# A change to a kernel

A Trainium2 kernel in raw Bass. Each change is traced through the code before it is run; then its result is given, and at the end why.

## The inputs

From the reference program:

~~~python
D_MODEL = 1024
BATCH = 1
SEQ = 256
DEPTH = 2
N_MIXERS = 2
N_A_LAYERS = (DEPTH + 1) // 2
N_B_LAYERS = DEPTH // 2
EPS = 1e-6
D_FF = ((8 * D_MODEL // 3 + 127) // 128) * 128
A_DK = 128
A_DV = 128
A_HEADS = D_MODEL // A_DK
A_CONV = 4
A_CHUNK = 64
B_HD = 64
B_HEADS = D_MODEL // B_HD
B_KV_HEADS = 4
B_WINDOW = 128
B_BLOCK = 128
DEPTH_2 = 1
HEAD_DIM = 64
ATTN_Q_HEADS = D_MODEL // (2 * HEAD_DIM)
ATTN_KV_HEADS = ATTN_Q_HEADS // 4
ATTN_GROUP = ATTN_Q_HEADS // ATTN_KV_HEADS
ATTN_WIDTH = ATTN_Q_HEADS * HEAD_DIM
KV_WIDTH = ATTN_KV_HEADS * HEAD_DIM
WINDOW = 128
BLOCK = 128
ROPE_THETA = 500000.0
ROT_DIM = HEAD_DIM // 4
RWKV_HEADS = D_MODEL // (2 * HEAD_DIM)
RWKV_WIDTH = RWKV_HEADS * HEAD_DIM
DECAY_RANK = 64
ICLR_RANK = 64
GATE_RANK = 128
N_BRANCH = 2
D_FF_2 = 4 * D_MODEL
PLE_DIM = 256
NORM_EPS = 1e-6
GN_EPS = 64e-5
O_Q = 0
O_K = O_Q + ATTN_WIDTH
O_V = O_K + KV_WIDTH
O_RWKV = O_V + KV_WIDTH
O_GATE = O_RWKV + RWKV_COLS
_drawn_inputs = setup_inputs
def setup_inputs(seed=0):
    out = dict(first_inputs(seed))
    for name, value in second_inputs(seed + 1).items():
        if name != "x":
            out[name + "_2"] = value
    return out
def setup_inputs(seed=0):
    import zlib
    import numpy as np
    out = dict(_drawn_inputs(seed))
    spreads = {}
    factors = {'ffn1_norm': 3.741,
     'ffn2_norm': 4.946,
     'a_out_norm': 4.998,
     'b_sinks': 8.577,
     'q_norm_2': 8.0,
     'k_norm_2': 8.0,
     'sink_2': 8.0,
     'w2_2': 4.435,
     'k_k_2': 4.038,
     'k_a_2': 3.266,
     'lnx_w_2': 3.857,
     'lnx_b_2': 8.0,
     'norm_ple_2': 26.328,
     'b_b_in': 6.519,
     'b_b_out': 6.877}
    for name, (base, spread) in spreads.items():
        noise = np.random.default_rng([zlib.crc32(name.encode()), seed]).standard_normal(out[name].shape)
        drawn = base * np.exp(spread * noise) if base else spread * noise
        out[name] = __import__('jax').numpy.asarray(drawn.astype(out[name].dtype))
    for name, factor in factors.items():
        out[name] = (out[name] * factor).astype(out[name].dtype)
    return out
~~~

## The kernel

This version passes the check below. Parts that the changes do not touch are left out, as marked.

~~~python
import numpy as np
import concourse.bass as bass
from concourse import mybir
F32 = mybir.dt.float32
F32R = mybir.dt.float32r
U32 = mybir.dt.uint32
ALU = mybir.AluOpType
ACT = mybir.ActivationFunctionType
AX = mybir.AxisListType
P = 128
T = 256
NB = T // P
D = 1024
# ... lines 14 to 22 left out
LEVELS = 7
# ... lines 24 to 40 left out
def constants():
# ... lines 42 to 59 left out
        for half in (0, 8):
# ... lines 61 to 63 left out
    up, upi, lo, loi = p < f, p <= f, p > f, p >= f
# ... lines 65 to 73 left out
    for lv in range(LEVELS - 1):
        b = 1 << lv
        low = (p // (2 * b) == f // (2 * b)) & (p // b % 2 == 1) & (f // b % 2 == 0)
# ... lines 77 to 86 left out
    at = 0
# ... lines 88 to 93 left out
    at = 0
# ... lines 95 to 115 left out
        self.nc, self.at, self.end = nc, at, end
# ... lines 117 to 149 left out
def build(nc, A, out, stop=None):
# ... lines 151 to 198 left out
    ident = constant("ident")
    ones = constant("ones")
    ones_head = constant("ones_head")
    eps_col = cst[:, CONST_AT["tiny"][0]:CONST_AT["tiny"][0] + 1]
    one_col = cst[:, CONST_AT["tiny"][0] + 3:CONST_AT["tiny"][0] + 4]
    D_ps = nc.alloc_psum_tensor("dense_ps", [P, 4, 512], F32)
    M_ps = nc.alloc_psum_tensor("mixer_ps", [P, 4, 512], F32)
# ... lines 206 to 210 left out
    def alone(eng):
        eng.nop().then_inc(sem("passed"), 1)
# ... lines 213 to 286 left out
    GROUPS_A = 2
    NEED_A = ((0, 0), (0, 4))
    HG = HEADS_A // GROUPS_A
# ... lines 290 to 293 left out
    at = m.at
# ... lines 295 to 297 left out
    m.at = at
# ... lines 299 to 304 left out
    at = m.at
    o_hi = m.take("o_hi", [P, 8, T], F32R)
    o_lo = m.take("o_lo", [P, 8, T], F32R)
    after_o, m.at = m.at, at
# ... lines 309 to 311 left out
    m.at = after_o
# ... lines 313 to 325 left out
    def banks(first, n, tensor=None):
        t = M_ps if tensor is None else tensor
        return t[:, first:first + n, :].rearrange("p b (s i) -> p (b s) i", i=P)
# ... lines 329 to 338 left out
    y_mm, y_kept, z_mm = sem("y_mm"), sem("y_kept"), sem("z_mm")
    x_up, inv_up = sem("x_up"), sem("inv_up")
    def blocks(ap, lv, odd):
        return ap.rearrange("p s (k e b) -> p s k e b", e=2, b=1 << lv)[:, :, :, odd, :]
    def merge_mask(name, lv):
        m_ = mask8(name)[:, 64 * lv:64 * lv + 64].rearrange("p (k b) -> p k b", b=1 << lv)
        return m_.unsqueeze(1).to_broadcast((P, 4, 64 >> lv, 1 << lv))
    def quads(pe, bank, half, lhs, rhs):
        for s4 in range(4):
            for q in range(2):
                p_ = slice(64 * q, 64 * q + 64)
                end_ = pe.matmul(bank[p_, P * s4 + 64 * q:P * s4 + 64 * q + 64], lhs(4 * half + s4)[p_, p_],
                                 rhs(4 * half + s4)[p_, p_], start=True, stop=True)
        return end_
    def inverse_pe(pe, nt_of, x, xt, y, ready, batch, last, beside=lambda lv: None):
        low, up = slice(64, P), slice(0, 64)
        for lv in range(LEVELS):
            for half in range(2):
                if lv == 0:
                    for s_, n_ in ready[half]:
                        pe.wait_ge(s_, n_)
                else:
                    pe.wait_ge(x_up, 12 * batch + 2 * (lv - 1) + half + 1)
                if lv < LEVELS - 1:
                    end_ = quads(pe, M_ps[:, half, :], half, nt_of, lambda s_: x[:, s_, :])
                else:
                    for s4 in range(4):
                        end_ = pe.matmul(M_ps[low, half, P * s4:P * s4 + 64], nt_of(4 * half + s4)[up, low],
                                         x[up, 4 * half + s4, up], start=True, stop=True)
                end_.then_inc(y_mm, 1)
            if lv == 0:
                beside(lv)
                continue
            for half in range(2):
                pe.wait_ge(y_kept, 12 * batch + 2 * (lv - 1) + half + 1)
                pe.wait_ge(inv_up, 14 * batch + 2 * (lv - 1) + half + 1)
                if lv < LEVELS - 1:
                    quads(pe, M_ps[:, half, :], half, lambda s_: xt[:, s_, :], lambda s_: y[:, s_, :])
                    end_ = quads(pe, D_ps[:, half, :], half, lambda s_: y[:, s_, :], lambda s_: xt[:, s_, :])
                else:
                    for s4 in range(4):
                        s_ = 4 * half + s4
                        if s4 in range(*last[0]):
                            end_ = pe.matmul(M_ps[low, half, P * s4:P * s4 + 64], xt[low, s_, low], y[low, s_, up],
                                             start=True, stop=True)
                        if s4 in range(*last[1]):
                            end_ = pe.matmul(D_ps[up, half, P * s4 + 64:P * s4 + P], y[low, s_, up], xt[low, s_, low],
                                             start=True, stop=True)
                end_.then_inc(z_mm, 1)
            beside(lv)
    def inverse_act(act, y, batch, beside=lambda lv: None):
        beside(0)
        for lv in range(1, LEVELS):
            for half in range(2):
                act.wait_ge(y_mm, 14 * batch + 2 * lv + half + 1)
                act.activation(y[:, 4 * half:4 * half + 4, :], banks(half, 1), ACT.Copy).then_inc(y_kept, 1)
            beside(lv)
    def inverse_dve(dve, nt_of, x, xt, batch, last, beside=lambda lv: None):
        for lv in range(LEVELS):
            for half in range(2):
                if lv == 0:
                    dve.wait_ge(y_mm, 14 * batch + half + 1)
                else:
                    dve.wait_ge(z_mm, 12 * batch + 2 * (lv - 1) + half + 1)
                alone(dve)
                for i, (out_, name) in enumerate(((x, "merge"), (xt, "merge_t"))):
                    to = out_[:, 4 * half:4 * half + 4, :]
                    if lv == LEVELS - 1:
                        a, b = last[i]
                        if a == b:
                            continue
                        rows_, cols_ = ((slice(64, P), slice(0, 64)), (slice(0, 64), slice(64, P)))[i]
                        data = banks(half, 1, D_ps) if i else banks(half, 1)
                        end_ = dve.tensor_copy(to[rows_, a:b, cols_], data[rows_, a:b, cols_])
                        continue
                    if lv == 0:
# ... lines 415 to 420 stand in the diff
                        end_.then_inc(x_up, 1)
                end_.then_inc(inv_up, 1)
            beside(lv)
    def qkv_tile(part, g, h=0):
        return 8 * part + HG * g + h
    def mixer_a_pe(pe, run_narrow, wide):
# ... lines 427 to 433 left out
        def gate_turned():
            pe.wait_ge(ba_kept, 1)
            for b in range(NB):
                last = pe.transpose(M_ps[:, 0, 16 * b:16 * b + 16], ba_fm[:, P * b:P * b + P], ident[0:16, 0:16])
# ... lines 438 to 443 left out
        def square_sums(g, which, to):
            for k in range(2):
                last = pe.matmul(to[:, k, :], ones,
# ... lines 447 to 456 left out
        def values_turned(g, to):
            for h in range(HG):
                for b in range(NB):
                    last = pe.transpose(to[:, 2 * h + b, :], qkv[:, qkv_tile(2, g, h), P * b:P * b + P], ident)
            last.then_inc(a_turn, 1)
        def keys_turned(g, to):
            for h in range(HG):
                last = pe.transpose(to[:, h, :], qkv[:, qkv_tile(1, g, h), 0:P], ident)
            last.then_inc(a_turn, 1)
        def gram(g, with_q):
            pe.wait_ge(a_norm, 2 * g + 1 + with_q)
            to = banks(2, 2, M_ps if with_q else D_ps)
            for h in range(HG):
                for b in range(NB):
                    b_ = slice(P * b, P * b + P)
                    last = pe.matmul(to[:, 2 * h + b, :], qkv[:, qkv_tile(1, g, h), b_],
                                     qkv[:, qkv_tile(0 if with_q else 1, g, h), b_], start=True, stop=True)
            last.then_inc(a_kq if with_q else a_kk, 1)
        def first_values(g, to):
            for h in range(HG):
                last = pe.matmul(to[:, h, :], SET_A[g]["inv_t"][:, 2 * h, :], SET_A[g]["v_tok"][:, 2 * h, :],
                                 start=True, stop=True)
            last.then_inc(a_v0, 1)
        def states(g, to):
            pe.wait_ge(a_vn0, g + 1)
            pe.wait_ge(a_kdec, g + 1)
            for h in range(HG):
                last = pe.matmul(to[:, h, :], SET_A[g]["k_dec"][:, h, :], v_new[:, 0, h, :], start=True, stop=True)
            last.then_inc(a_s, 1)
        def state_keys(g, to):
            pe.wait_ge(a_state, g + 1)
            for h in range(HG):
                last = pe.matmul(to[:, h, :], qkv[:, qkv_tile(1, g, h), P:T], state[:, h, :], start=True, stop=True)
            last.then_inc(a_ks, 1)
        def second_values(g, to):
            pe.wait_ge(a_rest, g + 1)
            for h in range(HG):
                last = pe.matmul(to[:, h, :], SET_A[g]["inv_t"][:, 2 * h + 1, :], rest[:, h, :], start=True, stop=True)
            last.then_inc(a_v1, 1)
        def outputs(g, to):
            pe.wait_ge(a_vn1, g + 1)
            att_t, q_dec = SET_A[g]["att_t"], SET_A[g]["q_dec"]
            for h in range(HG):
                pe.matmul(to[:, 2 * h, :], v_new[:, 0, h, :], att_t[:, 2 * h, :], start=True, stop=True)
                pe.matmul(to[:, 2 * h + 1, :], v_new[:, 1, h, :], att_t[:, 2 * h + 1, :], start=True, stop=False)
                last = pe.matmul(to[:, 2 * h + 1, :], state[:, h, :], q_dec[:, h, :], start=False, stop=True)
            last.then_inc(a_o, 1)
        def output_sums(g, to):
            pe.wait_ge(a_osq, g + 1)
            for k in range(2):
                last = pe.matmul(to[:, k, :], ones, sq[:, 2 * k:2 * k + 2, :].rearrange("p a t -> p (a t)"),
                                 start=True, stop=True)
            last.then_inc(a_oss, 1)
        def beside_input(c, kt):
# ... lines 511 to 523 left out
            if (c, kt) == (7, 7):
                pe.wait_ge(a_gate[4], 1)
                pe.wait_ge(a_gate[5], 1)
                values_turned(0, banks(0, 2))
# ... lines 528 to 533 left out
        def beside_first(lv):
            if lv == 0:
                keys_turned(0, banks(2, 1, D_ps))
# ... lines 537 to 545 left out
            if lv == 4:
                pe.wait_ge(a_ln, 4)
                values_turned(1, banks(2, 2, D_ps))
        def beside_second(lv):
            if lv == 0:
                keys_turned(1, banks(2, 1, D_ps))
                states(0, banks(3, 1, D_ps))
# ... lines 553 to 562 left out
        def inverse(g, beside):
# ... lines 564 to 566 left out
            for half in range(2):
                pe.wait_ge(inv_up, 14 * g + 13 + half)
# ... lines 569 to 589 left out
    def mixer_a_act(act, link, narrow, splits):
# ... lines 591 to 598 left out
        def conv(c):
# ... lines 600 to 606 left out
            if c == 2:
                act.wait_ge(ba_done, 1)
                act.activation(ba_fm[:, :], M_ps[0:16, 0, 0:T], ACT.Copy).then_inc(ba_kept, 1)
# ... lines 610 to 620 left out
        def roots(g, which):
            act.wait_ge(a_ln, 2 * g + which + 1)
            act.activation(squares_at(g, which), squares_at(g, which), ACT.Exp,
                           scale=-0.5).then_inc(a_rs, 1)
# ... lines 625 to 633 left out
        def z(c):
            act.activation(z_gate[:, 4 * c:4 * c + 4, :], D_ps[:, 2 * ((f0 + c) % 2):2 * ((f0 + c) % 2) + 2, :]
                           .rearrange("p a (k t) -> p (a k) t", t=T), ACT.Copy).then_inc(dense_drained, 1)
# ... lines 637 to 644 left out
        def state_kept(g):
            act.wait_ge(a_s, g + 1)
            act.activation(state[:, :, :], banks((3, 1)[g], 1, (D_ps, M_ps)[g]), ACT.Copy).then_inc(a_state, 1)
# ... lines 648 to 652 left out
        def output_root(g):
# ... lines 654 to 657 left out
            act.activation(r2, M_ps[:, (2, 0)[g]:(4, 2)[g], :].rearrange("p a t -> p (a t)"), ACT.Ln, bias=eps_col,
                           scale=1.0 / P).then_inc(a_oln, 1)
            act.wait_ge(a_oln, g + 1)
            act.activation(r2, r2, ACT.Exp, scale=-0.5).then_inc(a_ors, 1)
# ... lines 662 to 670 left out
        act.activation(gates[:, SOFT, :], gates[:, E_ABS, :], ACT.Ln, bias=one_col).then_inc(a_gate[1], 1)
# ... lines 672 to 711 left out
    def mixer_a_pool(pool):
        pool.wait_ge(ba_turned, 1)
        pool.tensor_copy(SET_A[0]["inv"][:, :, :], over_mid(ident, 8))
        pool.tensor_copy(SET_A[0]["inv_t"][:, :, :], over_mid(ident, 8)).then_inc(a_init, 1)
        pool.wait_ge(piece_used, PIECE_OF["a_out"])
        pool.tensor_copy(SET_A[1]["inv"][:, :, :], over_mid(ident, 8))
        pool.tensor_copy(SET_A[1]["inv_t"][:, :, :], over_mid(ident, 8)).then_inc(a_init, 1)
    def mixer_a_dve(dve, link, narrow, splits, split_act):
# ... lines 720 to 769 left out
        def values_kept(g):
            dve.wait_ge(a_turn, 2 * g + 1)
            data = banks(0, 2) if g == 0 else banks(2, 2, D_ps)
            dve.tensor_copy(SET_A[g]["v_tok"][:, :, :], data).then_inc(a_vtok, 1)
# ... lines 774 to 782 left out
        def attention(g):
            dve.wait_ge(a_kq, g + 1)
            dve.tensor_tensor(SET_A[g]["att_t"][:, :, :], banks(2, 2), dec_t[:, :, :], ALU.mult).then_inc(a_att, 1)
# ... lines 786 to 823 left out
        link(dve.scalar_tensor_tensor(out=gate(G_LOG), in0=gate(SOFT), scalar=-1.0, in1=over_free(small[:, 0:8], 2),
                                      op0=ALU.mult, op1=ALU.mult))
# ... lines 826 to 924 left out
    def att_act_steps(act, groups, small_, buf, base, places):
# ... lines 926 to 934 left out
        def turned_kept(n):
            act.wait_ge(att_turned, base + n + 1)
            keep = slice(0, groups[n]["keys"] // P)
            act.activation(buf["p_t"][:, n % 2, :, keep, :],
                           turn_at(n).rearrange("p b (t k q) -> p (b t) k q", t=2, k=NB)[:, :, keep, :],
                           ACT.Copy).then_inc(att_ptkept, 1)
# ... lines 941 to 988 left out
        half = slice(64 * (t % 2), 64 * (t % 2) + 64)
# ... lines 990 to 1138 left out
    at = m.at
# ... lines 1140 to 1142 left out
    m.at = at
    buf_c = att_buffers(m, "c")
    m.at = at2
    small_r = m.take("small_r", [P, 64])
    at = m.at
# ... lines 1148 to 1155 left out
    masks_c = {"ident": mm.take("ident_c", [P, P], F32R), "band": mm.take("band_c", [P, 2, T], F32R),
               "names": ("band_first", "band_last"), "at": 2}
    m.at = at
    x_r = m.take("x_r", [P, 8, P])
    xt_r = m.take("xt_r", [P, 8, P])
    ly_r = m.take("ly_r", [P, 8, P])
# ... lines 1162 to 1178 left out
    GRAM, X_R, XT_R, AR = (gram_raw, gram), (x_raw, x_r), (xt_raw, xt_r), (ar_raw, ar)
# ... lines 1180 to 1186 left out
    bn = (bn0, bn1)
    def y_n(i):
        return l_dec[:, 0, i, :]
    def y_c(i):
        return l_dec[:, 1, i, :]
    def y_sq(i):
        return a_lr[:, 0, i, :]
    def bonus(i):
        return a_lr[:, 1, i, :]
# ... lines 1196 to 1207 left out
    groups_c = [{"half": s_, "blk": b, "keys": T, "band": b,
                 "slots": (0, 2, 1, 3), "ot": 2 * s_, "sink": 32 + 4 * s_} for b in range(NB) for s_ in range(2)]
# ... lines 1210 to 1222 left out
    r_free, r_dec, r_init = sem("r_free"), sem("r_dec"), sem("r_init")
    r_sqk, r_ssk, r_ssm, r_rk, r_kd, r_pq, r_ex, r_ops = (sem(f"r_{n}") for n in (
        "sqk", "ssk", "ssm", "rk", "kd", "pq", "ex", "ops"))
    r_grm, r_g, r_vturn, r_vtok, r_bkt, r_bktok, r_bonus, r_bv = (sem(f"r_{n}") for n in (
        "gram", "g", "vturn", "vtok", "bkt", "bktok", "bonus", "bv"))
    r_w, r_wk, r_u, r_uk, r_s, r_sk, r_y, r_yk, r_mu, r_yc, r_ysq, r_var, r_rv, r_fin, r_split = (
        sem(f"r_{n}") for n in ("w", "wk", "u", "uk", "s", "sk", "y", "yk", "mu", "yc", "ysq", "var", "rv", "fin",
                                "split"))
# ... lines 1231 to 1236 stand in the diff
        return zs[:, 4 * k + i, :]
    def load_lora(act):
        act.wait_ge(dense_drained, 2 + FILL_OF["in2"])
        act.dma_start(lora[0:64, :, :], A["w2_2"][0].rearrange("d r c -> r d c")).then_inc(lora_loaded, 16)
        act.dma_start(lora[64:128, :, :], A["a2_2"][0].rearrange("d r c -> r d c")).then_inc(lora_loaded, 16)
        act.dma_start(g2w[:, :], A["g2_2"][0]).then_inc(lora_loaded, 16)
    def hybrid_pe(pe, run_narrow, wide):
# ... lines 1244 to 1247 left out
        def five(lhs, rhs):
            for i, (a, b) in enumerate(spans):
                last = pe.matmul(M_ps[:, i, 0:T * (b - a)], lhs, rhs[:, a:b, :].rearrange("p k t -> p (k t)"),
                                 start=True, stop=True)
            return last
        def rates(part, d, to):
            p_ = slice(64 * part, 64 * part + 64)
            for i in range(4):
                last = pe.matmul(to[:, i // 2, T * (i % 2):T * (i % 2) + T], lora[p_, d, P * i:P * i + P],
                                 zs[p_, 12, :], start=True, stop=True)
            last.then_inc(c_lora, 1)
        def norms():
            first = 2 * FOLDED.index(6)
            for which, src in enumerate((sq, sq_w)):
# ... lines 1262 to 1265 left out
        def key_square(i):
# ... lines 1267 to 1269 left out
            pe.matmul((D_ps if i else M_ps)[:, 2, 0:T], ones_head, kk_rs[:, :], start=True,
                      stop=True).then_inc(r_ssk, 1)
        def beside_input(c, kt):
# ... lines 1273 to 1275 left out
            if (c, kt) == (2, 6):
                pe.wait_ge(c_sq, 1)
                five(ones_head, sq).then_inc(c_ss, 1)
            if (c, kt) == (3, 5):
                pe.wait_ge(c_qk, 1)
                five(constant("rotate"), qk).then_inc(c_rot, 1)
                for b in range(NB):
                    last = pe.transpose(M_ps[:, 3, P * b:P * b + P], v_c[:, 0, P * b:P * b + P], ident)
# ... lines 1284 to 1310 left out
                pe.wait_ge(c_lsig, 1)
                rates(1, 1, M_ps[:, 0:2, :])
                pe.wait_ge(c_lsig, 2)
                key_square(0)
        run_narrow("in2", beside_input)
        def gram_quarter(i, n):
# ... lines 1317 to 1332 stand in the diff
                p_ = slice(64 * h, 64 * h + 64)
                if d == 0:
                    pe.matmul(o_[:, h, 0:2 * P], bk[p_, d, 0, b, :], ar_[p_, d, b, :, :].rearrange("p x t -> p (x t)"),
                              start=True, stop=True)
                else:
                    pe.matmul(o_[:, h, 0:P], ar_[p_, d, b, 0, :], bk[p_, d, 0, b, :], start=True, stop=True)
            if d == 1:
                for h in range(2):
                    p_ = slice(64 * h, 64 * h + 64)
                    pe.matmul(o_[:, h, P:2 * P], bk[p_, d, 0, b, :], ar_[p_, d, b, 1, :], start=True, stop=True)
            for h in range(2):
                p_ = slice(64 * h, 64 * h + 64)
# ... lines 1345 to 1347 left out
        def turned(i):
            pe.wait_ge(r_g, 4 * i + 4)
            for b in range(NB):
                last = pe.transpose(D_ps[:, 2, P * b:P * b + P], zs[:, 8 + i, P * b:P * b + P], ident)
            last.then_inc(r_vturn, 1)
            for d in range(2):
                for x in range(2):
# ... lines 1355 to 1375 stand in the diff
                    turned(i)
                if lv == 1 and i:
                    mean(i - 1)
                if lv == 2:
                    if i + 1 < RT:
                        key_square(i + 1)
                    bonus_sum(i)
                if lv == 3 and i:
# ... lines 1384 to 1391 stand in the diff
            gram_, ar_, x_, xt_ = GRAM[i % 2], AR[i % 2], X_R[i % 2], XT_R[i % 2]
            def quarter(n):
                if i + 1 < RT:
                    gram_quarter(i + 1, n)
            def solve(phase):
                pe.wait_ge(r_wk, 2 * i + phase + 1)
                for h in range(2):
                    for d in range(2):
                        s_ = 4 * h + 2 * d + (d if phase == 0 else 1 - d)
                        last = pe.matmul(M_ps[:, 1, P * (2 * h + d):P * (2 * h + d) + P], (xt_, x_)[d][:, s_, :],
# ... lines 1402 to 1412 left out
            pe.wait_ge(r_bktok, i + 1)
# ... lines 1414 to 1435 left out
            for b in range(NB):
                for d in range(2):
                    for h in range(2):
                        p_ = slice(64 * h, 64 * h + 64)
# ... lines 1440 to 1442 left out
            for b, d in ((0, 0), (1, 1), (0, 1), (1, 0)):
                if (b, d) == (0, 1):
                    pe.wait_ge(r_uk, 2 * i + 2)
                for h in range(2):
                    p_ = slice(64 * h, 64 * h + 64)
# ... lines 1448 to 1453 left out
            last = pe.matmul(M_ps[:, i // 2, T * (i % 2):T * (i % 2) + T], g2w[:, P * i:P * i + P], zs[:, 13, :],
                             start=True, stop=True)
        last.then_inc(c_lora, 1)
        for n in range(4):
            gram_quarter(0, n)
        pe.wait_ge(c_g, 1)
# ... lines 1460 to 1465 stand in the diff
        wide("out2", mg_hi, mg_lo, (m_ready, lambda r: r + 1))
    def hybrid_pool(pool):
        pool.wait_ge(dense_drained, 2 + FILL_OF["in2"])
        pool.memset(zp[:, :, 0:1], 0.0)
        pool.memset(zp[:, :, T + 1:T + 2], 0.0).then_inc(c_edge, 1)
        pool.wait_ge(c_edge, 1)
        for c, (a, b) in enumerate(Z_ROWS):
# ... lines 1473 to 1475 left out
        pool.tensor_copy(x_raw[:, :, :], over_mid(ident, 8))
        pool.tensor_copy(xt_raw[:, :, :], over_mid(ident, 8)).then_inc(r_init, 1)
        pool.wait_ge(r_free, 1)
        pool.wait_ge(r_g, 4)
        pool.tensor_copy(x_r[:, :, :], over_mid(ident, 8))
        pool.tensor_copy(xt_r[:, :, :], over_mid(ident, 8)).then_inc(r_init, 1)
    def hybrid_act(act, link, narrow, splits):
# ... lines 1483 to 1485 left out
        def rows_scaled(part):
# ... lines 1487 to 1490 left out
            for i in range(a, b):
                last = act.activation(zp[:, i, 1:T + 1], zp[:, i, 1:T + 1], ACT.Copy, scale=small[:, 32 + i:33 + i])
# ... lines 1493 to 1505 left out
        link(act.activation(rs_x[:, :], M_ps[:, 0, 0:T], ACT.Ln, bias=eps_col, scale=1.0 / D))
        act.activation(rs_x[:, :], rs_x[:, :], ACT.Exp, scale=-0.5).then_inc(rstd_ready, 1)
        act.wait_ge(norm_mixed, 1)
        link(act.activation(rstd[:, :], mean_w[:, :], ACT.Ln))
        act.activation(rstd[:, :], rstd[:, :], ACT.Exp, scale=-0.5).then_inc(rstd_ready, 1)
# ... lines 1511 to 1516 left out
        for i, (a, b) in enumerate([(0, 2), (2, 4), (4, 5)]):
            last = act.activation(sq[:, a:b, :].rearrange("p k t -> p (k t)"), M_ps[:, i, 0:T * (b - a)], ACT.Ln,
                                  bias=eps_col, scale=1.0 / 64)
        link(last)
        act.activation(sq[:, 0:5, :], sq[:, 0:5, :], ACT.Exp, scale=-0.5).then_inc(c_rs, 1)
# ... lines 1522 to 1544 left out
        def key_square(i):
            if i:
                act.wait_ge(r_ops, i)
            act.activation(kk_rs[:, :], z_row(1, i), ACT.Square, scale=of_tile("k_k_2", i)).then_inc(r_sqk, 1)
        def key_rated(i):
            act.activation(kd1[:, :, :], a_lr[:, :, i, :], ACT.Identity, scale=of_tile("k_a_2", i),
                           bias=small_r[:, 40 + i:41 + i]).then_inc(r_kd, 1)
        def cleared(tile):
            for q in range(4):
                last = act.activation(tile[:, 2 * q:2 * q + 2, :].rearrange("p s (x t) -> p (s x) t", t=P),
                                      over_mid(ones, 8), ACT.Copy, scale=0.0)
# ... lines 1556 to 1564 left out
        def key_root(i):
            act.wait_ge(r_ssm, i + 1)
            link(act.activation(kk_rs[:, :], kk_rs[:, :], ACT.Ln, scale=2.0 ** 24))
            act.activation(kk_rs[:, :], kk_rs[:, :], ACT.Exp, scale=-0.5,
                           bias=cst[:, CONST_AT["tiny"][0] + 2:CONST_AT["tiny"][0] + 3]).then_inc(r_rk, 1)
        def decays(i, d):
            sign = 1.0 - 2.0 * d
            act.wait_ge(r_pq, i + 1)
            act.activation(e3[:, d, 0:2, :], pq[:, d, :, :], ACT.Exp, scale=-DECAY_RATE * sign)
            last = act.activation(e3[:, d, 2, :], pq[:, d, 0, :], ACT.Exp, scale=DECAY_RATE * sign)
            if d:
                last.then_inc(r_ex, 1)
        def turned(i):
            act.wait_ge(r_vturn, i + 1)
            act.activation(v_tok_r[:, :, :], D_ps[:, 2, 0:T].rearrange("p (b i) -> p b i", i=P),
                           ACT.Copy).then_inc(r_vtok, 1)
            act.wait_ge(r_bkt, i + 1)
            act.activation(bk_tok[:, :, :, :], D_ps[:, 3, :].rearrange("p (d x i) -> p d x i", d=2, x=2),
                           ACT.Copy).then_inc(r_bktok, 1)
        def y_square(i):
            act.wait_ge(r_yc, i + 1)
# ... lines 1586 to 1592 stand in the diff
            more = i + 1 < RT
            def beside(lv):
                if lv == 0:
                    turned(i)
                    if more:
                        key_square(i + 1)
                        key_rated(i + 1)
                if lv == 1 and more and i:
                    act.wait_ge(r_y, i)
                    act.activation(X_R[(i + 1) % 2][:, :, :], over_mid(ident, 8), ACT.Copy)
                if lv == 2:
                    if i:
                        y_square(i - 1)
                    if more:
                        decays(i + 1, 0)
                if lv == 3 and more:
                    decays(i + 1, 1)
# ... lines 1610 to 1616 stand in the diff
                act.activation(w_sys[:, :, :], banks(0, 1), ACT.Copy).then_inc(r_wk, 1)
            if i and i + 1 < RT:
                act.activation(XT_R[(i + 1) % 2][:, :, :], over_mid(ident, 8), ACT.Copy).then_inc(r_init, 1)
            act.wait_ge(r_y, i + 1)
            act.activation(y_n(i), D_ps[:, 1, 0:T], ACT.Copy).then_inc(r_yk, 1)
# ... lines 1622 to 1625 left out
        act.activation(gg[:, :, :], M_ps[:, 0:2, :].rearrange("p b (k t) -> p (b k) t", t=T), ACT.Copy).then_inc(c_g, 1)
        act.activation(small_r[:, 32:40], small_r[:, 32:40], ACT.Exp, scale=DECAY_RATE).then_inc(r_dec, 1)
# ... lines 1628 to 1630 left out
        for i in range(RT):
            inverse(i)
            apply(i)
        y_square(RT - 1)
        y_root(RT - 1)
# ... lines 1636 to 1639 left out
    def hybrid_dve(dve, link, narrow, splits, split_act, by_rms):
        f0 = FILL_OF["in2"]
        def keep(c, q):
# ... lines 1643 to 1645 left out
            elif c == 1:
# ... lines 1647 to 1695 left out
        for i, (a, b) in enumerate([(0, 2), (2, 4), (4, 5)]):
# ... lines 1697 to 1724 left out
        both = small_r[:, 16:32].rearrange("p (c b) -> p c b", b=2)
# ... lines 1726 to 1750 left out
        def key_max(i):
            dve.wait_ge(r_ssk, i + 1)
            dve.tensor_scalar(kk_rs[:, :], (D_ps if i else M_ps)[:, 2, 0:T], 1e-24, None, ALU.max).then_inc(r_ssm, 1)
        def key_now(i):
# ... lines 1755 to 1757 left out
            link(dve.tensor_tensor(bk[:, :, 1, :, :], kd1[:, :, :].rearrange("p d (b t) -> p d b t", t=P),
                                   by_dir(z_row(1, i)), ALU.mult))
        def key_bonus(i, d):
            if i:
                dve.wait_ge(r_bonus, i)
            dve.scalar_tensor_tensor(out=by_chunk(bn[d][:, :]), in0=bk[:, d, 1, :, :], scalar=of_tile("r_k_2", 4 * d + i),
                                     in1=by_chunk(z_row(0, i)), op0=ALU.mult, op1=ALU.mult)
        def receptance(i):
# ... lines 1766 to 1768 left out
            dve.tensor_tensor(AR[i % 2][:, :, :, 1, :], by_dir(z_row(0, i)), e_of(0), ALU.mult)
        def key_unit(i):
# ... lines 1771 to 1773 left out
            link(dve.scalar_tensor_tensor(out=kk[:, :], in0=z_row(1, i), scalar=of_tile("k_k_2", i), in1=kk_rs[:, :],
# ... lines 1775 to 1785 left out
        def masked(i, n):
            dve.wait_ge(r_grm, 4 * i + n + 1)
            if i >= 2:
                dve.wait_ge(r_y, i - 1)
            for h in range(2):
                last = dve.copy_predicated(out=GRAM[i % 2][:, 4 * h + n, :], mask=mask8("mask_fwd" if n < 2 else "mask_bwd"),
                                           data=quarter_banks(n)[:, h, :])
# ... lines 1793 to 1802 stand in the diff
            link(dve.scalar_tensor_tensor(out=y_n(i), in0=y_c(i), scalar=of_tile("lnx_w_2", i), in1=y_sq(i),
                                          op0=ALU.mult, op1=ALU.mult))
            link(dve.scalar_tensor_tensor(out=y_n(i), in0=y_n(i), scalar=of_tile("lnx_b_2", i), in1=bonus(i),
                                          op0=ALU.add, op1=ALU.add))
            dve.tensor_tensor(z_row(0, i), y_n(i), gg[:, i, :], ALU.mult).then_inc(r_fin, 1)
        def inverse(i):
            more = i + 1 < RT
            def beside(lv):
                if lv == 0 and more:
                    scans(i + 1)
                if lv == 1:
                    if more:
                        less(i + 1)
                    if i:
                        centre(i - 1)
                if lv == 2 and more:
                    key_max(i + 1)
                    key_now(i + 1)
                if lv == 3:
                    bonus_kept(i)
                    if more:
                        key_bonus(i + 1, 0)
                        key_bonus(i + 1, 1)
                if lv == 4 and more:
                    receptance(i + 1)
                    key_unit(i + 1)
                if lv == 5 and more:
                    key_rate(i + 1)
                    key_in(i + 1)
                if lv == 6:
                    if more:
                        key_out(i + 1)
# ... lines 1835 to 1842 stand in the diff
            dve.tensor_copy(u_tok[:, phase, :, 0:64], u_[:, 0, :, 0:64])
            dve.tensor_copy(u_tok[:, phase, :, 64:128], u_[:, 1, :, 64:128]).then_inc(r_uk, 1)
        def apply(i):
            more = i + 1 < RT
            if i == 0:
# ... lines 1848 to 1854 left out
            for d in range(2):
                last = dve.scalar_tensor_tensor(out=s_bd[:, d, :], in0=D_ps[:, 0, P * d:P * d + P],
                                                scalar=small_r[:, 32 + 4 * d + i:33 + 4 * d + i], in1=ones_head,
# ... lines 1858 to 1881 left out
        for i in range(RT):
            inverse(i)
            apply(i)
        centre(RT - 1)
        finished(RT - 1)
        dve.wait_ge(r_fin, RT)
# ... lines 1888 to 1895 left out
        for e in range(2):
            wait_half(dve, "up_attn", e)
            k4 = slice(4 * e, 4 * e + 4)
# ... lines 1899 to 1901 left out
        for e in range(2):
            wait_half(dve, "up_rwkv", e)
            dve.wait_ge(c_lsig, 5)
            for k in (4 * e, 4 * e + 2):
                k2 = slice(k, k + 2)
# ... lines 1907 to 1925 left out
    def ple_dve(dve, link, splits, norm):
# ... lines 1927 to 1935 left out
        for e in range(2):
            dve.wait_ge(p_gate, e + 1)
            k4 = slice(4 * e, 4 * e + 4)
            link(dve.tensor_tensor(ple_gate[:, k4, :], ple_gate[:, k4, :], ple_out[:, k4, :], ALU.mult))
            dve.tensor_tensor(xT[:, k4, :], xT[:, k4, :], ple_gate[:, k4, :], ALU.add).then_inc(x_final, 1)
    with nc.Block() as block:
        @block.sync
        def _(sp):
# ... lines 1944 to 1962 left out
            def load_gated(job):
# ... lines 1964 to 1966 left out
                def chunk(c, j, turn):
                    for r in range(2):
                        cols_ = w[:, 4 * r:4 * r + 4, :, bass.ds(c * 2 * P, 2 * P)]
                        load_piece(p0 + 2 * j + r, cols_[:, :, 0, :], cols_[:, :, 1, :], turn)
# ... lines 1971 to 1985 left out
            def load_narrow(job):
                w = A[others[job]][0].rearrange("(k p) n -> p k n", p=P)
                p0, n = PIECE_OF[job], COUNT_OF[job]
                def chunk(c, j, turn):
                    for r in range(2):
# ... lines 1991 to 1996 left out
                        cols_ = w[:, 4 * r:4 * r + 4, bass.ds(first, 512)]
# ... lines 1998 to 2054 left out
            for s in STAGES:
                for j in jobs_of.get(s, []):
                    if j == "up_rwkv":
                        sp.wait_ge(r_y, RT - 1)
# ... lines 2059 to 2066 left out
        def _(pe):
# ... lines 2068 to 2114 left out
            def wide(job, mh, ml, ready=None, beside=lambda k: None, midway=lambda: None, halves=False,
# ... lines 2116 to 2120 left out
                for r in range(n):
                    p = p0 + r
                    pe.wait_ge(lo_ready, p + 1)
                    if ready:
                        pe.wait_ge(ready[0], ready[1](r))
# ... lines 2126 to 2186 left out
            for s in STAGES[1:-1]:
                if s not in LATE_SCALE and s != "ple":
                    norm(s)
                if s in ("ffn0", "ffn1", "ffn2", "ffn3", "ffn4"):
                    up, down = jobs_of[s]
# ... lines 2192 to 2234 left out
        def _(act):
            link = Chain(act, sem("act_chain"))
            ahead = [0]
            def split_hi(turn=0, q=0):
# ... lines 2239 to 2243 left out
                act.activation(w_hi[:, p % SLOTS, :], raw[:, p % SLOTS, :], ACT.Copy).then_inc(hi_ready, 1)
# ... lines 2245 to 2297 left out
            def norm(stage):
# ... lines 2299 to 2342 left out
                link(act.activation(rstd[:, :], (D_ps if stage == "ple" else M_ps)[:, 0, 0:T], ACT.Ln, bias=eps_col,
                                    scale=1.0 / D))
                act.activation(rstd[:, :], rstd[:, :], ACT.Exp,
                               scale=-1.0 if stage == "ffn4" else -0.5).then_inc(rstd_ready, 1)
# ... lines 2347 to 2351 left out
            act.activation(xT[:, 4:8, :], D_ps[:, :, 0:T], ACT.Copy).then_inc(dense_drained, 2)
            for s in STAGES[1:-1]:
                norm(s)
                if s in ("ffn0", "ffn1", "ffn2", "ffn3", "ffn4"):
                    up, down = jobs_of[s]
                    f0 = FILL_OF[up]
                    def body(c, q):
                        act.wait_ge(gate_scaled, chunk_of[up] + c + 1)
                        act.activation(act2[:, q, :, :], act2[:, q, :, :], ACT.Silu).then_inc(act_ready, 1)
                    def body_relu(c):
                        if c:
                            act.wait_ge(g_ready, chunk_of[up] + 2 * c)
# ... lines 2364 to 2386 left out
            for e in range(2):
                act.wait_ge(out_turned, e + 1)
                act.activation(y_tok[:, :, 512 * e:512 * e + 512], M_ps[:, 2 * e:2 * e + 2, :],
                               ACT.Copy).then_inc(out_kept, 1)
        @block.vector
        def _(dve):
# ... lines 2393 to 2493 left out
            def residual(job, scale):
                f0 = FILL_OF[job]
                for e in range(2):
# ... lines 2497 to 2499 left out
                    dve.scalar_tensor_tensor(out=x2, in0=D_ps[:, pair:pair + 2, :].rearrange("p a n -> p (a n)"),
                                             scalar=scale, in1=x2, op0=ALU.mult, op1=ALU.add).then_inc(dense_drained, 1)
# ... lines 2502 to 2531 left out
            for s in STAGES[1:-1]:
# ... lines 2533 to 2536 left out
                if s in ("ffn0", "ffn1", "ffn2", "ffn3", "ffn4"):
                    up, down = jobs_of[s]
                    f0, c0 = FILL_OF[up], chunk_of[up]
                    def body(c, q):
# ... lines 2541 to 2545 left out
                        dve.wait_ge(act_ready, chunk_of[up] + c + 1)
# ... lines 2547 to 2549 left out
                    def body_square(c):
                        for b in range(2):
                            dve.wait_ge(act_ready, chunk_of[up] + 2 * c + b + 1)
# ... lines 2553 to 2599 left out
~~~

## The check

Each version is built for the chip and then run in the instruction-level simulator with its race detector on. The run must end, and the outputs must be finite and agree with the reference within bounds. A version can fail by a data race, a semaphore race, a deadlock, NaN or inf, wrong values, a read of memory that it has not written, or a refusal by the build. The simulator fills memory that was never written with NaN and refuses most reads of bytes that still belong to an earlier tile.

## Change 1, to the kernel above

~~~diff
--- before.py
+++ after.py
@@ -415,6 +415,91 @@
                         data = nt_of(half) if i else banks(half, 1)
                     else:
                         data = banks(half, 1, D_ps) if i else banks(half, 1)
+                    end_ = dve.copy_predicated(out=blocks(to, lv, i), mask=merge_mask(name, lv),
+                                               data=blocks(data, lv, i))
+                    if i == 0:
+                        end_.then_inc(x_up, 1)
+                end_.then_inc(inv_up, 1)
+            beside(lv)
+    def bank_pair(half):
+        return M_ps[:, 2 * half:2 * half + 2, :].rearrange("p b (s i) -> p (b s) i", i=2 * P)[:, :, 0:P]
+    def crossed(pe, half, lhs, rhs):
+        low, up = slice(64, P), slice(0, 64)
+        to = bank_pair(half)
+        for s4 in range(2):
+            for s_, a, b in ((s4, up, up), (s4, low, low), (s4 + 2, up, low), (s4 + 2, low, up)):
+                end_ = pe.matmul(to[b, s_, b], lhs(4 * half + s_)[a, a], rhs(4 * half + s_)[a, a], start=True, stop=True)
+        return end_
+    def inverse4_pe(pe, nt_of, x, xt, y, ready, batch, beside):
+        low, up = slice(64, P), slice(0, 64)
+        for lv in range(LEVELS):
+            for half in range(2):
+                to = bank_pair(half)
+                if lv == 0:
+                    if half == 0:
+                        for s_, n_ in ready:
+                            pe.wait_ge(s_, n_)
+                    for s4 in range(4):
+                        for a in (up, low):
+                            pe.matmul(to[a, s4, a], nt_of(4 * half + s4)[a, a], ident[a, a], start=True, stop=True)
+                    for s4 in range(4):
+                        for a, b in ((up, low), (low, up)):
+                            b = b if s4 >= 2 else a
+                            end_ = pe.matmul(D_ps[b, half, P * s4 + b.start:P * s4 + b.stop], ident[a, a],
+                                             nt_of(4 * half + s4)[a, a], start=True, stop=True)
+                else:
+                    pe.wait_ge(x_up, 12 * batch + 2 * (lv - 1) + half + 1)
+                    if lv < LEVELS - 1:
+                        end_ = crossed(pe, half, nt_of, lambda s_: x[:, s_, :])
+                    else:
+                        for s4 in range(4):
+                            b = low if s4 < 2 else up
+                            end_ = pe.matmul(to[b, s4, up], nt_of(4 * half + s4)[up, low], x[up, 4 * half + s4, up],
+                                             start=True, stop=True)
+                end_.then_inc(y_mm, 1)
+            if lv == 0:
+                beside(lv)
+                continue
+            for half in range(2):
+                to = bank_pair(half)
+                pe.wait_ge(y_kept, 12 * batch + 2 * (lv - 1) + half + 1)
+                pe.wait_ge(inv_up, 14 * batch + 2 * (lv - 1) + half + 1)
+                if lv < LEVELS - 1:
+                    crossed(pe, half, lambda s_: xt[:, s_, :], lambda s_: y[:, s_, :])
+                    end_ = quads(pe, D_ps[:, half, :], half, lambda s_: y[:, s_, :], lambda s_: xt[:, s_, :])
+                else:
+                    for s4 in range(2, 4):
+                        s_ = 4 * half + s4
+                        pe.matmul(to[low, s4, up], xt[up, s_, up], y[up, s_, up], start=True, stop=True)
+                    for s4 in range(2):
+                        s_ = 4 * half + s4
+                        end_ = pe.matmul(D_ps[up, half, P * s4 + 64:P * s4 + P], y[low, s_, up], xt[low, s_, low],
+                                         start=True, stop=True)
+                end_.then_inc(z_mm, 1)
+            beside(lv)
+    def inverse4_act(act, y, batch, beside):
+        beside(0)
+        for lv in range(1, LEVELS):
+            for half in range(2):
+                act.wait_ge(y_mm, 14 * batch + 2 * lv + half + 1)
+                act.activation(y[:, 4 * half:4 * half + 4, :], bank_pair(half), ACT.Copy).then_inc(y_kept, 1)
+            beside(lv)
+    def inverse4_dve(dve, x, xt, batch, beside):
+        for lv in range(LEVELS):
+            for half in range(2):
+                if lv == 0:
+                    dve.wait_ge(y_mm, 14 * batch + half + 1)
+                else:
+                    dve.wait_ge(z_mm, 12 * batch + 2 * (lv - 1) + half + 1)
+                alone(dve)
+                for i, (out_, name, data) in enumerate(((x, "merge", bank_pair(half)),
+                                                        (xt, "merge_t", banks(half, 1, D_ps)))):
+                    to = out_[:, 4 * half:4 * half + 4, :]
+                    if lv == LEVELS - 1:
+                        a, b = NEED_R[i]
+                        rows_, cols_ = ((slice(64, P), slice(0, 64)), (slice(0, 64), slice(64, P)))[i]
+                        end_ = dve.tensor_copy(to[rows_, a:b, cols_], data[rows_, a:b, cols_])
+                        continue
                     end_ = dve.copy_predicated(out=blocks(to, lv, i), mask=merge_mask(name, lv),
                                                data=blocks(data, lv, i))
                     if i == 0:
@@ -1231,6 +1316,10 @@
     m_ready, p_gate = sem("m_ready"), sem("p_gate")
     NEED_R = ((2, 4), (0, 2))
     RT = 4
+    def mean_bank(i):
+        return M_ps[:, 2, 0:T] if i == RT - 1 else D_ps[:, 3, 0:T]
+    def variance_bank(i):
+        return M_ps[:, 3, 0:T] if i == RT - 1 else D_ps[:, 2, 0:T]
     def quarter_banks(n):
         return (M_ps if n % 2 == 0 else D_ps)[:, 2:4, :]
     def z_row(k, i):
@@ -1317,16 +1406,14 @@
             d, b = divmod(n, 2)
             ar_ = AR[i % 2]
             pe.wait_ge(r_ops, i + 1)
-            if n == 0:
+            if n == 1:
+                pe.wait_ge(r_ssm, i + 1)
                 if i:
+                    pe.wait_ge(r_bktok, i)
                     pe.wait_ge(r_bv, i)
                 if i >= 2:
                     pe.wait_ge(r_rv, i - 1)
-            elif n == 1:
-                pe.wait_ge(r_ssm, i + 1)
-                if i:
-                    pe.wait_ge(r_bktok, i)
-            else:
+            elif n > 1:
                 pe.wait_ge(r_g, 4 * i + n - 1)
             o_ = quarter_banks(n)
             for h in range(2):
@@ -1355,21 +1442,24 @@
                     last = pe.transpose(D_ps[:, 3, P * (2 * d + x):P * (2 * d + x) + P], bk[:, d, x, d, :], ident)
             last.then_inc(r_bkt, 1)
         def bonus_sum(i):
+            pe.wait_ge(r_bktok, i + 1)
             if i:
                 pe.wait_ge(r_yc, i)
             for d in range(2):
-                last = pe.matmul(M_ps[:, 2, 0:T], ones_head, bn[d][:, :], start=d == 0, stop=d == 1)
+                last = pe.matmul(D_ps[:, 3, 0:T], ones_head, bn[d][:, :], start=d == 0, stop=d == 1)
             last.then_inc(r_bonus, 1)
         def mean(i):
             pe.wait_ge(r_yk, i + 1)
             if i == RT - 1:
                 pe.wait_ge(r_bv, RT)
-            pe.matmul(M_ps[:, 2, 0:T], ones_head, y_n(i), start=True, stop=True).then_inc(r_mu, 1)
+            else:
+                pe.wait_ge(r_bktok, i + 2)
+            pe.matmul(mean_bank(i), ones_head, y_n(i), start=True, stop=True).then_inc(r_mu, 1)
         def variance(i):
             pe.wait_ge(r_ysq, i + 1)
-            if i == RT - 1:
-                pe.wait_ge(r_rv, RT - 1)
-            pe.matmul(M_ps[:, 3, 0:T], ones_head, y_sq(i), start=True, stop=True).then_inc(r_var, 1)
+            if i < RT - 2:
+                pe.wait_ge(r_ssm, i + 3)
+            pe.matmul(variance_bank(i), ones_head, y_sq(i), start=True, stop=True).then_inc(r_var, 1)
         def inverse(i):
             def beside(lv):
                 if lv == 0:
@@ -1384,8 +1474,8 @@
                     variance(i - 1)
             if i:
                 pe.wait_ge(r_yk, i)
-            inverse_pe(pe, lambda s_: GRAM[i % 2][:, s_, 0:P], X_R[i % 2], XT_R[i % 2], ly_r,
-                       [[(r_g, 4 * i + 4), (r_init, i + 1)], []], GROUPS_A + i, NEED_R, beside)
+            inverse4_pe(pe, lambda s_: GRAM[i % 2][:, s_, 0:P], X_R[i % 2], XT_R[i % 2], ly_r,
+                        [(r_g, 4 * i + 4), (r_init, i + 1)], GROUPS_A + i, beside)
             for half in range(2):
                 pe.wait_ge(inv_up, 14 * (GROUPS_A + i) + 13 + half)
         def apply(i):
@@ -1460,6 +1550,7 @@
         for i in range(RT):
             inverse(i)
             apply(i)
+        pe.wait_ge(r_rv, RT - 1)
         mean(RT - 1)
         wide("up_attn", ao_hi_c, ao_lo_c, None, lambda k: variance(RT - 1) if k == 0 else None)
         wide("up_rwkv", rw_hi, rw_lo, (r_split, lambda r: r + 1))
@@ -1586,7 +1677,7 @@
             act.activation(y_sq(i), y_c(i), ACT.Square).then_inc(r_ysq, 1)
         def y_root(i):
             act.wait_ge(r_var, i + 1)
-            link(act.activation(y_sq(i), M_ps[:, 3, 0:T], ACT.Ln, scale=1.0 / 64,
+            link(act.activation(y_sq(i), variance_bank(i), ACT.Ln, scale=1.0 / 64,
                                 bias=cst[:, CONST_AT["tiny"][0] + 1:CONST_AT["tiny"][0] + 2]))
             act.activation(y_sq(i), y_sq(i), ACT.Exp, scale=-0.5).then_inc(r_rv, 1)
         def inverse(i):
@@ -1610,7 +1701,7 @@
                     key_root(i + 1)
                 if lv == 4 and i:
                     y_root(i - 1)
-            inverse_act(act, ly_r, GROUPS_A + i, beside)
+            inverse4_act(act, ly_r, GROUPS_A + i, beside)
         def apply(i):
             for phase in range(2):
                 act.wait_ge(r_w, 2 * i + phase + 1)
@@ -1793,10 +1884,10 @@
             last.then_inc(r_g, 1)
         def bonus_kept(i):
             dve.wait_ge(r_bonus, i + 1)
-            dve.tensor_tensor(bonus(i), M_ps[:, 2, 0:T], z_row(2, i), ALU.mult).then_inc(r_bv, 1)
+            dve.tensor_tensor(bonus(i), D_ps[:, 3, 0:T], z_row(2, i), ALU.mult).then_inc(r_bv, 1)
         def centre(i):
             dve.wait_ge(r_mu, i + 1)
-            dve.scalar_tensor_tensor(out=y_c(i), in0=M_ps[:, 2, 0:T], scalar=-1.0 / 64, in1=y_n(i), op0=ALU.mult,
+            dve.scalar_tensor_tensor(out=y_c(i), in0=mean_bank(i), scalar=-1.0 / 64, in1=y_n(i), op0=ALU.mult,
                                      op1=ALU.add).then_inc(r_yc, 1)
         def finished(i):
             dve.wait_ge(r_rv, i + 1)
@@ -1835,8 +1926,7 @@
                     if i:
                         finished(i - 1)
             dve.wait_ge(r_init, i + 1)
-            inverse_dve(dve, lambda half: GRAM[i % 2][:, 4 * half:4 * half + 4, 0:P], X_R[i % 2], XT_R[i % 2],
-                        GROUPS_A + i, NEED_R, beside)
+            inverse4_dve(dve, X_R[i % 2], XT_R[i % 2], GROUPS_A + i, beside)
         def solved(i, phase):
             dve.wait_ge(r_u, 2 * i + phase + 1)
             u_ = banks(1, 1).rearrange("p (h d) i -> p h d i", h=2)
~~~

### Trace

1. Hunks, in order.
- `bank_pair`, `crossed`, `inverse4_pe/act/dve`: half h now uses M_ps banks 2h and 2h+1, plus D_ps bank h. Semaphores are `y_mm`, `y_kept`, `z_mm`, `x_up`, `inv_up`.
- `mean_bank`, `variance_bank`: D3 and D2, or M2 and M3 for tile 3.
- `gram_quarter`: waits move from n == 0 to n == 1.
- `bonus_sum`, `mean`, `variance`: new banks and new waits.
- `inverse` on PE, ACT and DVE: new callees.
- `pe.wait_ge(r_rv, RT - 1)` comes before the last `mean`.
- `y_root`, `bonus_kept`, `centre`: reads moved to the new banks.

2. Shape of `bank_pair(half)`: two banks of 512 split by i = 256 give 4 slots of 256, cut to 128. Half 0: slots 0 and 1 are in M0 (columns 0 and 256), slots 2 and 3 in M1. Half 1: M2 and M3. Each matmul writes 64 columns inside one bank, which is legal.

3. Are the crossed blocks algebraically right? At level 0, D for slots 2 and 3 takes `ident[a, a]` times `nt[a, a]` to the other half, so xt keeps the up block at low and the reverse. From level 1, `crossed(nt, x)` puts y of slots 2 and 3 crossed as well. The second `crossed(xt, y)` multiplies `xt[up, up]` by `y[up, up]`, both belonging to the low block, and places the result at low, so x is uncrossed. `quads(y, xt)` leaves xt crossed. The merge condition depends on p//b and f//b, and a shift of 64 in both keeps it for levels 0 to 5. The values agree.

4. Last level: y goes to low for slots 0 and 1, to up for 2 and 3. Then `to[low, s4, up]` uses `xt[up]` and `y[up]` for slots 2 and 3, and D[up] uses `y[low]` and `xt[low]` for slots 0 and 1. DVE copies x 2:4 and xt 0:2, matching `NEED_R`. `solve` reads xt for d = 0 (slots 4h, 4h+1) and x for d = 1 (slots 4h+2, 4h+3), so the crossed xt slots are never consumed.

5. Semaphore counts: y_mm gets 14 per batch, z_mm and y_kept 12, x_up 12 (the last level skips it by `continue`), inv_up 14. Waits such as `12 * batch + 2 * (lv - 1) + half + 1` fit these. For batch 2, level 0 ends at y_mm 30 and DVE waits 29 and 30.

6. M2 and M3 now belong to half 1 during the inverse. Who else uses them? The first gram quarter of tile i+1 comes after the PE waits `inv_up` 14*batch+13 and +14, so DVE has read them. Masking is done before the next inverse through `r_g` 4i+4. For tile 0, key_max reads M2; `r_ops` 1 follows key_root, which waits `r_ssm`. No overlap there.

7. D3 traffic: `turned(i)` writes it and ACT raises r_bktok to i+1. `mean(i-1)` waits bktok i+1. `bonus_sum(i)` waits bktok i+1 and r_yc i. Gram n = 1 of tile i+1 waits r_bktok and r_bv at i+1. For i = 2: 3, then r_yc 2, then r_bv 3. Ordered.

8. D2 traffic: `key_square(i+1)` is read by key_max; `variance(i-1)` waits r_ssm i+2 when i-1 < 2. With i = 1 it waits 3, but r_ssm counts key_max(0), (1), (2), so 3 is key_max(2), the right one. For i = 3 no key_square remains, and r_ysq follows `turned(3)` on the ACT queue. Gram n = 1 of tile 3 waits r_rv 2, covering variance(1). Ordered.

9. Could these waits deadlock? The PE at level 2 waits r_yc, raised by DVE at beside 1 after the PE's level 1 z_mm and mean. At level 3 it waits r_ssm from DVE at beside 2. `r_rv` 3 comes from ACT's y_root(2) at level 4 of inverse 3. No cycle appears in the printed lines.

10. PE writes against each other: the Trainium skill, page "PSUM — Partial Sum Buffer", says two TensorE writes from different row tiles of one tiling mode into one bank × quadrant collide, and that software must synchronize them. In `crossed`, bank 2h takes up→up and low→low, and bank 2h+1 takes up→low and low→up. Each bank and half of the partitions has one row tile, so this closes. `quads` into D has rows equal to columns, so it closes too.

11. Is level 0 equally separated? M: `to[a, s4, a]` has rows equal to columns in both banks, so it closes. D: `b = b if s4 >= 2 else a` with target `D_ps[b, half, ...]`, one single bank for all four slots. For half 0 the sequence into D0 is: s4 = 1 up→up, low→low; s4 = 2 up→low, low→up. The write low→low comes from rows 64–127 into partitions 64–127 of D0. The next, up→low, comes from rows 0–63 into the same partitions of D0. Only columns differ (192–255 against 320–383).

12. Does anything order these two? No semaphore lies between them; y_mm is raised only by the last. The skill's page "TensorE: Matmul & The Clock Gate" says matmuls on different tiles run concurrently, about 4 ns apart. They also complete in order, but a completion order does not prevent simultaneous writes into one bank. The same happens between low→low and up→low, and between up→up and low→up, for both halves and all four tiles. Old level 0 wrote no D at all, so this access is new.

13. Weighing: counts, values, bank hand-overs and waits close. The one open place is level 0's D write, where two row tiles reach one bank × quadrant back to back, unlike every other matmul group traced here. It recurs on every schedule of the PE queue. The forecast is a PSUM bank conflict; the remaining doubt is whether the detector counts two matmuls of one queue as such a conflict.

Verdict before the run: it fails with a data race (chance of passing: 40 in 100).

### Result

The version failed with a data race.

~~~text
PsumBankConflict: PSUM bank conflict (core 0): PE WRITE(dense_ps) and the earlier PE WRITE(dense_ps) both use PSUM bank 0, partitions 64-95, and nothing orders them: the earlier instruction is PE instruction #9685 and engine PE is only synchronized with PE instructions through #9673. PSUM collision: two Tensor Engine matmuls from different row tiles (stationary operands at SBUF partitions 64 and 0, tiling mode 64x64) write the same PSUM bank quadrant (partitions 64-127 and 64-127) without ordering. The PE array runs different row tiles of one tiling mode concurrently; on trn2 this is NRT error 1004 (PSUM_COLLISION) at 4 or more fp32 columns per matmul and silently wrong sums at 1-2 columns.
Prior Instruction I-9219 :  PE Matmult out=[dt.float32@dense_ps_set+131264:[[2048, 64], [1, 64]]] in=[dt.float32@gram_raw_148_set+262720:[[4096, 64], [1, 64]], dt.float32@cst_53_set+147776:[[2308, 64], [1, 64]]] start_tensor_calc=True stop_tensor_calc=True tile_size=(64, 64) tile_position=(64, 64) 
Current Instruction I-9220 :  PE Matmult out=[dt.float32@dense_ps_set+131392:[[2048, 64], [1, 64]]] in=[dt.float32@gram_raw_148_set+1024:[[4096, 64], [1, 64]], dt.float32@cst_53_set:[[2308, 64], [1, 64]]] start_tensor_calc=True stop_tensor_calc=True tile_size=(64, 64) tile_position=(0, 64) 
~~~

## Trying a fix

Step 11 found this fault. The prior write, tile position (64, 64), is slot 1's low to low block at dense_ps bank 0; the current one, (0, 64), is slot 2's up to low block, 128 bytes-address units times four columns on, in the same partitions, unordered as step 12 says.

~~~diff
--- before.py
+++ after.py
@@ -446,6 +446,6 @@
                         for a, b in ((up, low), (low, up)):
                             b = b if s4 >= 2 else a
-                            end_ = pe.matmul(D_ps[b, half, P * s4 + b.start:P * s4 + b.stop], ident[a, a],
-                                             nt_of(4 * half + s4)[a, a], start=True, stop=True)
+                            end_ = pe.matmul(D_ps[b, half, P * s4 + b.start:P * s4 + b.stop], ident[:, a],
+                                             nt_of(4 * half + s4)[:, a], start=True, stop=True)
                 else:
                     pe.wait_ge(x_up, 12 * batch + 2 * (lv - 1) + half + 1)
~~~

With `ident[:, a]` and `nt_of(...)[:, a]` every level 0 write into D_ps takes all 128 rows, so only one row tile is left in that bank. The other 64 rows of `ident[:, a]` are zero, so the values stay, provided the whole gram tile is finite; `cleared` likely ensures that. Counts and space do not change. Remaining risks are the 128 by 64 tile at column 64 and a later fault hidden behind this one, such as an earlier reader of D_ps. Chance of passing: 77 in 100.

The patched version passed the check.

The run confirms the patched version in the simulator; it was not run on a chip. The patch cures the fault: all level 0 writes into `D_ps` share one row tile. It gives up only their 64-row tiling. "128 bytes-address units times four columns on" is false: 131392 − 131264 is 128 fp32 columns. That the gram tile is finite, "`cleared` likely ensures", was a guess at left-out lines.

## Why change 1 failed

The rule that decides the case stands in the message and on the Trainium skill's page "PSUM — Partial Sum Buffer": different row tiles of one tiling mode may not write one bank × quadrant unsynchronized, and disjoint columns do not help. Before the change, level 0 wrote no D, and `quads` kept rows equal to columns. A chip would fail too: the page gives error 1004, measured, at 4 or more fp32 columns per matmul, and these write 64.

The trace in hindsight. The forecast before the run was right, and by the right cause; steps 11 and 12 hold. Step 4 has one false phrase, "the crossed xt slots are never consumed": `solve` skips them, but `inverse4_pe` reads xt slots 2 and 3 in `crossed` and `quads` at levels 1 to 5, and in `xt[up, s_, up]` at the last level. Step 6's "`r_ops` 1 follows key_root" rests on left-out DVE lines. The first run settles the doubt of step 13: the detector does count two matmuls of one PE queue.

To carry over. When matmuls of one tiling mode come from different row tiles, list for each PSUM bank and 32-partition quadrant which row tiles write it within one unsynchronized run, including the boundary between loop trips; two different row tiles there can collide even on disjoint columns and one queue.
